# A change to a kernel

A Trainium2 kernel in raw Bass for eight cores. Each change is traced through the code before it is run; then its result is given, and at the end why.

## The inputs

From the reference program:

~~~python
D_MODEL = 2048
BATCH = 4
SEQ = 8192
DEPTH = 1
DEC_BATCH = 32
DEC_SEQ = 16
PAST_LEN = 2048
CHUNK = 64
N_LEFT_CHUNKS = 8
KV_WINDOW = N_LEFT_CHUNKS * CHUNK
BAND = KV_WINDOW + CHUNK
D_ATTN = D_MODEL // 2
N_HEADS_A = 8
HEAD_DIM = D_ATTN // N_HEADS_A
MAX_REL = 256
D_SGU = D_MODEL // 2
N_GROUPS_B = 8
GROUP_DIM_B = D_SGU // N_GROUPS_B
SGU_CHUNK = 128
D_FF = 5632
CONV_W = 3
EPS = 1e-6
SPLITS = (D_ATTN, 2 * D_ATTN, 3 * D_ATTN, 3 * D_ATTN + D_SGU, 3 * D_ATTN + 2 * D_SGU,
          3 * D_ATTN + 2 * D_SGU + D_MODEL)
D_IN = 3 * D_ATTN + 2 * D_SGU + 2 * D_MODEL
kernel_name = "hybrid_chunk_attn_sgu_convffn_step"
def setup_inputs(seed: int = 0) -> dict:
    key = jax.random.key(seed)
    ks = jax.random.split(key, 24)
    f32 = jnp.float32
    nrm = lambda k, shape, scale: jax.random.normal(k, shape, f32) * scale
    L = min(KV_WINDOW, PAST_LEN)
    return {
        "x_prompt": nrm(ks[0], (BATCH, SEQ, D_MODEL), 1.0),
        "x_sample": nrm(ks[1], (DEC_BATCH, DEC_SEQ, D_MODEL), 1.0),
        "cache_k": nrm(ks[2], (DEPTH, DEC_BATCH, L, N_HEADS_A, HEAD_DIM), 1.0),
        "cache_v": nrm(ks[3], (DEPTH, DEC_BATCH, L, N_HEADS_A, HEAD_DIM), 1.0),
        "cache_ffn_conv": nrm(ks[4], (DEPTH, DEC_BATCH, CONV_W - 1, 2 * D_FF), 1.0),
        "norm_mix_g": 1.0 + nrm(ks[5], (DEPTH, D_MODEL), 0.02),
        "w_in": nrm(ks[6], (DEPTH, D_MODEL, D_IN), D_MODEL ** -0.5),
        "rel_bias": nrm(ks[7], (DEPTH, N_HEADS_A, 2 * MAX_REL + 1), 0.5),
        "sgu_norm_g": 1.0 + nrm(ks[8], (DEPTH, D_SGU), 0.02),
        "w_s": nrm(ks[9], (DEPTH, N_GROUPS_B, SGU_CHUNK, SGU_CHUNK), SGU_CHUNK ** -0.5),
        "b_s": 1.0 + nrm(ks[10], (DEPTH, N_GROUPS_B, SGU_CHUNK), 0.1),
        "w_branch_a": nrm(ks[11], (DEPTH, D_ATTN, D_MODEL), D_ATTN ** -0.5),
        "w_branch_b": nrm(ks[12], (DEPTH, D_SGU, D_MODEL), D_SGU ** -0.5),
        "w_out": nrm(ks[13], (DEPTH, D_MODEL, D_MODEL), D_MODEL ** -0.5),
        "norm_ffn_g": 1.0 + nrm(ks[14], (DEPTH, D_MODEL), 0.02),
        "w_up": nrm(ks[15], (DEPTH, D_MODEL, 2 * D_FF), D_MODEL ** -0.5),
        "conv_w": nrm(ks[16], (DEPTH, CONV_W, 2 * D_FF), CONV_W ** -0.5),
        "conv_b": nrm(ks[17], (DEPTH, 2 * D_FF), 0.01),
        "w_down": nrm(ks[18], (DEPTH, D_FF, D_MODEL), D_FF ** -0.5),
        "norm_final_g": 1.0 + nrm(ks[19], (D_MODEL,), 0.02),
    }
~~~

## The kernel

This version passes the check below. Parts that the changes do not touch are left out, as marked.

~~~python
import numpy as np
import concourse.bass as bass
import concourse.mybir as mybir
from concourse.bass_utils import run_bass_kernel_spmd
F32 = mybir.dt.float32
BF16 = mybir.dt.bfloat16
AF = mybir.ActivationFunctionType
ALU = mybir.AluOpType
D = 2048
DIN = 9216
DFF = 5632
NH = 8
HALO = 576
NTOK = 4096
NSB = 64
NEXT = NSB + 2
WIDE = 512 + NEXT
NBLK = 144
BLOCKS = []
EPS = 1e-6
NEG = -30000.0
class _Op:
    __slots__ = ("eng", "fn", "idx", "deps", "signal", "sig_val", "dma_key", "dma_val", "waits", "gid", "total")
class Sched:
# ... lines 25 to 34 left out
        op.eng = eng
# ... lines 36 to 40 left out
        op.total = False
# ... lines 42 to 80 left out
    def op(self, eng, fn, reads=(), writes=()):
        return self._add(eng, fn, reads, writes)
    def dma(self, eng, out, in_, reads=(), writes=(), sem=None, total=False):
        self._dma_building = True
        op = self._add(eng, lambda e, out=out, in_=in_: e.dma_start(out=out, in_=in_), reads, writes)
        self._dma_building = False
        op.dma_key = sem
        op.total = total
        c = self.dma_cnt.get(sem, 0) + 1
        self.dma_cnt[sem] = c
        op.dma_val = 16 * c
        return op
    def finish(self, same_eng_dist=4):
# ... lines 94 to 114 left out
        for e in self.ENGS:
# ... lines 116 to 122 left out
            eng_sem[e] = nc.alloc_semaphore(f"s_{e}")
            print(f"[sched] {e}: {len(self.ops[e])} ops, {cnt} signals", flush=True)
        dma_sem = {k: nc.alloc_semaphore(f"d_{i}") for i, k in enumerate(self.dma_cnt)}
        print(f"[sched] {len(dma_sem)} dma sems", flush=True)
        for e in self.ENGS:
            waited = {}
            for op in self.ops[e]:
                req = {}
                for d in op.deps:
                    if d.dma_key is not None:
                        key = ("d", d.dma_key)
                        sem = dma_sem[d.dma_key]
                        val = d.dma_val
                    else:
                        key = ("e", d.eng)
                        sem = eng_sem[d.eng]
                        val = d.sig_val
                    if val > req.get(key, (None, 0))[1]:
                        req[key] = (sem, val)
                w = []
                for key, (sem, val) in req.items():
                    if val > waited.get(key, 0):
                        waited[key] = val
                        w.append((sem, val))
# ... lines 147 to 149 left out
        def run(e, eng):
            es = eng_sem[e]
            for op in self.ops[e]:
                for sem, val in op.waits:
                    eng.wait_ge(sem, val)
# ... lines 155 to 159 left out
            if e == "sp":
                for sem, val in final_waits:
                    eng.wait_ge(sem, val)
# ... lines 163 to 177 left out
    def tensor(self, name, shape, dt, off):
        return self.nc.alloc_sbuf_tensor_at(name, list(shape), dt, offset=self.base + off)
    def span(self, key, off, nb):
        assert 0 <= off and off + nb <= self.nbytes, (self.name, key, off, nb)
        self.cuts |= {off, off + nb}
        self.spans[key] = (off, off + nb)
    def keys(self, key):
        if self.marks is None:
            self.marks = sorted(self.cuts)
            self.memo = {}
        if key not in self.memo:
            a, b = self.spans[key]
            self.memo[key] = [(self.name, m) for m in self.marks if a <= m < b]
        return self.memo[key]
def build(n_main=8, do_ext=True):
    nc = bass.Bass("TRN2", target_bir_lowering=False)
    S = Sched(nc)
    BLOCKS.clear()
    def din(name, shape, dt=F32):
        return nc.dram_tensor(name, list(shape), dt, kind="ExternalInput").ap()
    def dout(name, shape):
        return nc.dram_tensor(name, list(shape), F32, kind="ExternalOutput").ap()
    def dscr(name, shape, dt=BF16):
        return nc.dram_tensor(name, list(shape), dt, kind="Internal").ap()
    xT_d = din("xT", [D, HALO + NTOK])
# ... lines 203 to 206 left out
    wblk_d = din("wblk", [NBLK, 128, 4096])
# ... lines 208 to 218 left out
    wscr = dscr("wscr", [NBLK, 128, 4096])
    tb_s = dscr("tb_s", [128, NH * 640], F32)
# ... lines 221 to 226 left out
    nvbs_d = dout("nvbs", [64, 1024])
# ... lines 228 to 230 left out
    RX = Region(nc, "RX", 32768)
# ... lines 232 to 234 left out
    xnH = RX.tensor("xnH_sb", [128, 16, HALO], BF16, 0)
# ... lines 236 to 239 left out
    VC = RX.tensor("VC_sb", [128, 4, 1024], BF16, 8192)
# ... lines 241 to 257 left out
    wbd = RX.tensor("wbd_sb", [128, NH, 64], BF16, o)
    RX.span("wbd", o, 1024)
    o += 1024
    pbN = RX.tensor("pbN_sb", [128, 512], BF16, o)
    RX.span("pbN", o, 1024)
# ... lines 263 to 268 stand in the diff
    for s_ in range(32):
        RA.span(("act", s_), ACTB * s_, ACTB)
    hst = RA.tensor("hst_sb", [128, 16, HALO], F32, 0)
    for k in range(16):
        RA.span(("hst", k), HALO * 4 * k, HALO * 4)
    OV = 24 * ACTB
    xst = RA.tensor("xst_sb", [128, 4, 512], F32, OV)
    for s_ in range(4):
# ... lines 277 to 281 left out
    for s_ in range(4):
        RA.span(("hx", s_), OV + 6912 + 288 * s_, 288)
        RA.span(("tas", s_), OV + 8064 + 256 * s_, 256)
    RT = Region(nc, "RT", 20608)
    TB = RT.tensor("TB_sb", [128, NH, 640], F32, 0)
# ... lines 287 to 298 left out
    tmpf = sb("tmpf_sb", [128, NTMP, 514], F32)
    NPB = 3
    pbf = sb("pbf_sb", [128, NPB, 512], BF16)
    NWB = 5
    wbuf = sb("wbuf_sb", [128, NWB, 4096], BF16)
# ... lines 304 to 308 left out
    onesb = sb("onesb_sb", [128, 128], BF16)
    honesb = sb("honesb_sb", [128, 128], BF16)
    onesD = sb("onesD_sb", [128, 128], BF16)
    hist = sb("hist_sb", [128, 88, 2], F32)
    cols = sb("cols_sb", [128, 64], F32)
    print("[build] sbuf bytes remaining", nc.sbuf_bytes_remaining, flush=True)
    ps = [nc.alloc_psum_tensor(f"ps{i}", [128, 512], F32) for i in range(8)]
    st = {"mm": 0, "tmp": 0, "pb": 0, "wb": 0, "ev": 0, "hx": 0, "col": 0, "su": 0}
    resv = set()
    def next_mm():
        while True:
            i = st["mm"] % 8
            st["mm"] += 1
            if i not in resv:
                return i
# ... lines 324 to 327 left out
    def next_pb():
        i = st["pb"] % NPB
        st["pb"] += 1
        return i
# ... lines 332 to 338 left out
    def A(s):
        return RA.keys(("act", s))
    def pk(b):
        return [("ps", b)]
    TBK = [RT.keys(("TB", h)) for h in range(NH)]
    TBALL = sum(TBK, [])
    def mm(b, out, lhsT, rhs, start, stop, reads, skip=False):
        S.op("pe", lambda e: e.matmul(out, lhsT, rhs, start=start, stop=stop, skip_group_check=skip),
             reads=reads, writes=pk(b))
    scr_idx = {}
    scr_state = {}
    wring = {"slots": [(wbuf[:, i, :], [("wb", i)], i) for i in range(NWB)]}
    def extra_slots(on):
        base = [(wbuf[:, i, :], [("wb", i)], i) for i in range(NWB)]
        if on:
            base += [(wx[i][:, :], RT.keys(("wx", i)), NWB + i) for i in range(2)]
# ... lines 355 to 367 stand in the diff
            scr_idx[rk] = len(scr_idx)
            assert scr_idx[rk] < NBLK
# ... lines 370 to 383 stand in the diff
        S.dma("sp", dst, src, reads=(), writes=keys, sem=("setup", st["su"]))
    for k in range(16):
        S.dma("sp", xT[:, k, :], xT_d[k * 128:(k + 1) * 128, HALO:HALO + 512], reads=(), writes=X(k), sem=("x", k))
    S.dma("sp", xTe[:], xe_d, reads=(), writes=sum([XE(k) for k in range(16)], []), sem="xe")
    setup_load(gcols[:], gcols_d, ["gcols"])
    for k in range(16):
        S.dma("sp", hst[:, k, :], xT_d[k * 128:(k + 1) * 128, 0:HALO], reads=(), writes=RA.keys(("hst", k)), sem=("hst", k))
# ... lines 391 to 396 left out
    def rkeys(c0, n):
        return [("rinv", v) for v in (False, True) if (c0 + n > 512 if v else c0 < 512)]
    class Stats:
        def __init__(self, sets, lag=2):
# ... lines 401 to 409 left out
        def chunk(self, si, src, keys, eng):
            c0, n = self.sets[si]
            p = next_pb()
            if eng == "act":
                S.op("act", lambda e: e.activation(pbf[:, p, 0:n], src, AF.Square), reads=keys, writes=[("pb", p)])
            else:
                S.op("dve", lambda e: e.tensor_tensor(pbf[:, p, 0:n], src, src, ALU.mult), reads=keys, writes=[("pb", p)])
            self.pend.append((si, p, n))
            while len(self.pend) > self.lag:
                self._mm()
# ... lines 420 to 467 left out
    S.dma("sp", tb_s, TB[:].rearrange("p h m -> p (h m)"), reads=TBALL, writes=["tb_s"], sem="tbst")
# ... lines 469 to 471 left out
    for g in range(NH):
        t = 4 + (g % 2)
        S.dma("sp", tmpf[:, t, 0:128], wsT_d[g], reads=(), writes=[("tmpf", t)], sem=("tmpf", t))
# ... lines 475 to 480 left out
    for s_ in range(4):
        S.dma("sp", wbd[16 * s_:16 * s_ + 16, :, 16 * s_:16 * s_ + 16], wsT[0:16, :, 0:16], reads=["wsT"] + KWBD,
              writes=[("wbdl", s_)], sem="wbdl", total=True)
# ... lines 484 to 497 left out
    def fm_group(nk, lhs_of, wkeys, rhs_of, rhs_keys, sets):
        banks = [next_mm() for _ in sets]
# ... lines 500 to 503 left out
    def xn_rhs(k, c0, n):
        return xn[:, k, c0:c0 + n]
    def xn_keys(k):
        return [("xn", k)]
    def act_rhs(slot_of):
# ... lines 509 to 515 stand in the diff
        for hf in range(2):
            b = next_mm()
            for k in range(16):
                wv, wk = wl[2 * hf + k // 8]
                mm(b, ps[b][0:nt, 0:512], lhs_of(k), wv[:, k % 8, :], k == 0, k == 15, wk + lhs_keys(k))
            t = next_tmp()
            ts.append(t)
            S.op("act", lambda e, b=b, t=t: e.activation(tmpf[0:nt, t, 0:512], ps[b][0:nt, 0:512], AF.Gelu),
                 reads=pk(b), writes=[("tmpf", t)])
            p = next_pb()
            S.op("dve", lambda e, t=t, p=p, hf=hf: e.scalar_tensor_tensor(
                pbf[0:nt, p, 0:512], tmpf[0:nt, t, 0:512], 1.0, tmpf[0:nt, t, 0:512], ALU.mult, ALU.mult,
                accum_out=cols[0:nt, c + hf:c + hf + 1]),
# ... lines 529 to 538 stand in the diff
                 reads=[("tmpf", t), ("cols", c + 3)], writes=dkeys(hf))
        if out_dram is not None:
            for hf in range(2):
                t = ts[hf]
                tg = next_tmp()
                S.dma("sp", tmpf[0:64, tg, 0:512], gsgu_d[hf * 512:hf * 512 + 512].partition_broadcast(64), reads=(),
                      writes=[("tmpf", tg)], sem=("tmpf", tg))
                S.op("dve", lambda e, t=t, tg=tg: e.scalar_tensor_tensor(tmpf[0:64, t, 0:512], tmpf[0:64, t, 0:512],
                                                                        cols[0:64, c + 3:c + 4], tmpf[0:64, tg, 0:512],
                                                                        ALU.mult, ALU.mult),
                     reads=[("tmpf", t), ("tmpf", tg), ("cols", c + 3)], writes=[("tmpf", t)])
                S.dma("act", out_dram[:, hf * 512:hf * 512 + 512], tmpf[0:64, t, 0:512], reads=[("tmpf", t)], writes=(),
                      sem=("tmpf", t))
# ... lines 552 to 563 stand in the diff
            for cc in range(2):
                c = c2 + cc
                banks = fm_group(16, lambda k: wv[:, k, cc * 128:(cc + 1) * 128], wk, xn_rhs, xn_keys, sets)
                for b, (c0, n) in zip(banks, sets):
                    S.op("act", lambda e, b=b, c0=c0, n=n, c=c: e.activation(act[:, 8 + c, c0:c0 + n], ps[b][:, 0:n], AF.Gelu),
                         reads=pk(b), writes=A(8 + c))
    def sgu_stage(first):
        for g in range(NH):
            b = next_mm()
            for j in range(4):
                mm(b, ps[b][:, j * 128:(j + 1) * 128], act[:, 16 + 2 * j + g // 4, (g % 4) * 128:(g % 4 + 1) * 128],
                   wsT[:, g, :], True, True, A(16 + 2 * j + g // 4) + ["wsT"])
            t = next_tmp()
            S.op("dve", lambda e, g=g, b=b, t=t: e.scalar_tensor_tensor(
                tmpf[:, t, 0:512].rearrange("p (j i) -> p j i", i=128), ps[b][:, 0:512].rearrange("p (j i) -> p j i", i=128),
                gcols[:, 48 + g:49 + g], BS[:, g, :].unsqueeze(1).to_broadcast([128, 4, 128]), ALU.mult, ALU.add),
                reads=pk(b) + ["BS", "gcols"], writes=[("tmpf", t)])
            S.op("dve", lambda e, g=g, t=t: e.tensor_tensor(act[:, 8 + g, 0:512], tmpf[:, t, 0:512], act[:, 8 + g, 0:512], ALU.mult),
                 reads=[("tmpf", t)] + A(8 + g), writes=A(8 + g))
            if first:
                b = next_mm()
                sl = slice((g % 4) * 128, (g % 4 + 1) * 128)
                mm(b, ps[b][:, 0:64], act[0:64, 24 + g // 4, sl], wbd[0:64, g, :], True, True,
                   A(24 + g // 4) + KWBD + [("wbdl", q) for q in range(4)])
                mm(b, ps[b][:, 64:66], act[:, 26 + g // 4, sl], wsT[:, g, 126:128], True, True, A(26 + g // 4) + ["wsT"])
                t = next_tmp()
                S.op("dve", lambda e, g=g, b=b, t=t: e.scalar_tensor_tensor(
                    tmpf[:, t, 0:64].rearrange("p (s i) -> p s i", i=16), ps[b][:, 0:64].rearrange("p (s i) -> p s i", i=16),
                    gcols[:, 48 + g:49 + g], BS[:, g, 0:16].unsqueeze(1).to_broadcast([128, 4, 16]), ALU.mult, ALU.add),
                    reads=pk(b) + ["BS", "gcols"], writes=[("tmpf", t)])
                S.op("dve", lambda e, g=g, b=b, t=t: e.scalar_tensor_tensor(
                    tmpf[:, t, 64:66], ps[b][:, 64:66], gcols[:, 48 + g:49 + g], BS[:, g, 126:128], ALU.mult, ALU.add),
                    reads=pk(b) + ["BS", "gcols"], writes=[("tmpf", t)])
                S.op("dve", lambda e, g=g, t=t: e.tensor_tensor(act[:, 8 + g, 512:WIDE], tmpf[:, t, 0:NEXT], act[:, 8 + g, 512:WIDE],
                                                                ALU.mult),
                     reads=[("tmpf", t)] + A(8 + g), writes=A(8 + g))
# ... lines 600 to 609 left out
    def evac_k(c, b, c0, n, slot0, out_kv):
        for kind, a, m, off in pieces(c0, n):
            if kind == "m":
                pos = slot0 * 128 + a
                copy_op(ev_eng(), KT[:, c, pos:pos + m], ps[b][:, off:off + m], pk(b), kt_keys(c, pos, m))
                if out_kv:
                    t = next_tmp()
                    copy_op("act", tmpf[:, t, 0:m], ps[b][:, off:off + m], pk(b), [("tmpf", t)])
                    S.dma("act", nk_d[c * 128:(c + 1) * 128, a:a + m], tmpf[:, t, 0:m], reads=[("tmpf", t)], writes=(),
                          sem=("tmpf", t))
            else:
# ... lines 621 to 623 left out
                S.dma("act", nks_d[c * 128:(c + 1) * 128, :], tmpf[:, t, 0:64], reads=[("tmpf", t)], writes=(), sem=("tmpf", t))
    def evac_kh(c, banks):
        copy_op("act", kx[:, c, :], ps[banks[0]][:, 0:64], pk(banks[0]), RX.keys("kx"))
        copy_op("dve", KT[:, c, 512:736], ps[banks[0]][:, 64:288], pk(banks[0]), kt_keys(c, 512, 224))
        copy_op("act", KT[:, c, 736:1024], ps[banks[1]][:, 0:288], pk(banks[1]), kt_keys(c, 736, 288))
    def v_block(wl, lhs_of, lhs_keys, nt, hf, dst, dkeys, out=None, eng=None, step=None):
        b = next_mm()
        for k in range(16):
            wv, wk = wl[k // 8]
# ... lines 633 to 637 left out
        if out is not None:
            t = next_tmp()
            copy_op("act", tmpf[0:n2, t, 0:512], ps[b][0:n2, 0:512], pk(b), [("tmpf", t)])
            S.dma("act", out, tmpf[0:n2, t, 0:512], reads=[("tmpf", t)], writes=(), sem=("tmpf", t))
# ... lines 642 to 645 left out
    def v_half(hf, slot0, first, out_kv):
        wl = v_loads(hf)
        cs = slice(hf * 512, hf * 512 + 512)
        for j in range(4):
            yield from v_block(wl, lambda k, j=j: xn[:, k, j * 128:(j + 1) * 128], xn_keys, 128, hf,
                               VR[:, slot0 + j, cs], [("VR", slot0 + j, hf)],
                               out=nv_d[j * 128:(j + 1) * 128, cs] if out_kv else None, step=True)
        if first:
            yield from v_block(wl, lambda k: xn[:, k, 512:WIDE], xn_keys, NEXT, hf, VS[0:64, cs], RX.keys("VS"),
                               out=nvs_d[:, cs], step=True)
            for j in range(4):
                yield from v_block(wl, lambda k, j=j: xnH[:, k, 64 + 128 * j:192 + 128 * j], lambda k: RX.keys(("xnH", k)), 128, hf,
                                   VR[:, 4 + j, cs], [("VR", 4 + j, hf)], step=True)
            yield from v_block(wl, lambda k: xnH[:, k, 0:64], lambda k: RX.keys(("xnH", k)), 64, hf, vx[0:64, cs],
                               RX.keys("vx"), step=True)
    def fm_steps(lhs_of, wk, sets, banks, rhs=xn_rhs, rkeys=xn_keys):
        for k in range(16):
            for b, (c0, n) in zip(banks, sets):
# ... lines 664 to 685 stand in the diff
    def gate_load(f2, which):
        c0 = (5120 if which == 0 else 7168) + f2 * 128
        return wload("w_in", 0, 16, c0, c0 + 256)
    def run_all(gen):
        for _ in gen:
            pass
    held = {}
    def gate_fill(fs, sets, wg):
        for f in fs:
            for which in range(2):
                wv, wk = wg[which]
                banks = [next_mm() for _ in sets]
                for b in banks:
                    resv.add(b)
                yield from fm_steps(lambda k: wv[:, k, (f % 2) * 128:(f % 2 + 1) * 128], wk, sets, banks)
                held[(f, which)] = banks
                yield
# ... lines 703 to 720 stand in the diff
            c0 = max(2 * kb, 2 * b0)
# ... lines 722 to 728 stand in the diff
        sbk = AT_S[n % 2]
        mm(sbk, ps[sbk][:, 0:nq], KT[:, h, sl * 128:(sl + 1) * 128], act[:, h, q0:q0 + nq], True, True, [("KT", h, sl)] + A(h))
        t = next_tmp()
        S.op("dve", lambda e: e.scalar_tensor_tensor(tmpf[:, t, 0:nq], ps[sbk][:, 0:nq], 60.0, TB[:, h, m0:m0 + nq],
                                                     ALU.min, ALU.add), reads=pk(sbk) + TBK[h], writes=[("tmpf", t)])
        p = next_pb()
        S.op("act", lambda e: e.activation(pbf[:, p, 0:nq], tmpf[:, t, 0:nq], AF.Exp), reads=[("tmpf", t)], writes=[("pb", p)])
        it["p"] = p
    def attn_back(it):
        h, sl, q0, nq, p = it["h"], it["sl"], it["q0"], it["nq"], it["p"]
        mm(AT_O, ps[AT_O][:, q0:q0 + nq], VR[:, sl, h * 128:(h + 1) * 128], pbf[:, p, 0:nq], it["first"], False,
# ... lines 740 to 791 stand in the diff
                cnt["end"] = True
            cnt["pulled"] += 1
        def after_item():
            cnt["items"] += 1
            want = total * cnt["items"] / 64
            while cnt["pulled"] < want and not cnt["end"]:
                pull()
# ... lines 799 to 805 stand in the diff
        for n in range(len(items) + LA):
            if n >= LA:
                attn_back(items[n - LA])
            if n < len(items):
                ready(items[n]["h"])
                attn_front(n, items[n])
            if n >= LA:
# ... lines 813 to 828 stand in the diff
                if r < 4:
                    mm(sb_, ps[sb_][:, cb:cb + 2], KT[:, h, (7 - r) * 128:(8 - r) * 128], act[:, h, 576:578], True, True,
                       [("KT", h, 7 - r)] + AQ[h])
                else:
                    mm(sb_, ps[sb_][0:64, cb:cb + 2], kx[:, h, :], act[:, h, 576:578], True, True, RX.keys("kx") + AQ[h])
        t = next_tmp()
        for r in range(5):
            np_ = 128 if r < 4 else 64
            m0 = 126 + 128 * r if r < 4 else 574
            S.op("dve", lambda e, r=r, np_=np_, m0=m0, t=t: e.scalar_tensor_tensor(
# ... lines 839 to 856 stand in the diff
                cb = r * 16 + h * 2
                if r < 4:
# ... lines 859 to 915 stand in the diff
            wa = wload("w_a", 0, 8, f2 * 128, (f2 + 2) * 128)
            wb = wload("w_b", 0, 8, f2 * 128, (f2 + 2) * 128)
            for cc in range(2):
                f = f2 + cc
                cs = slice(cc * 128, (cc + 1) * 128)
                tt = []
                for which, (wg, wbr, base) in enumerate(((wga, wa, 24), (wgb, wb, 8))):
                    wv, wk = wg
                    if (f, which) in held:
                        banks = held.pop((f, which))
                        for b in banks:
                            resv.discard(b)
                    else:
                        banks = fm_group(16, lambda k: wv[:, k, cs], wk, xn_rhs, xn_keys, sets)
# ... lines 930 to 934 left out
                    banks = fm_group(8, lambda k: vv[:, k, cs], vk, act_rhs(lambda k: base + k), lambda k: A(base + k), sets)
# ... lines 936 to 945 left out
    def out_proj(sets, first):
        stt = Stats([(0, 512), (512, NEXT)] if first else [(0, 512)])
        for c2 in range(0, 16, 2):
            wv, wk = wload("w_out", 0, 16, c2 * 128, (c2 + 2) * 128)
            for cc in range(2):
                c = c2 + cc
                banks = fm_group(16, lambda k: wv[:, k, cc * 128:(cc + 1) * 128], wk, act_rhs(mslot), lambda k: A(mslot(k)), sets)
# ... lines 953 to 990 left out
        kh, kt = RA.keys(("hx", i)), RA.keys(("tas", i))
# ... lines 992 to 1024 left out
    def ffn(sets, first, side):
# ... lines 1026 to 1030 left out
        for (ga0, ga1) in ((0, 6), (6, 11)):
# ... lines 1032 to 1068 left out
            for f2 in range(0, 16, 2):
                banks = [[next_mm() for _ in dsets] for _ in range(2)]
                for s0, s1 in halves:
                    wv, wk = wload("w_down", kc0 + s0, kc0 + s1, f2 * 128, (f2 + 2) * 128)
# ... lines 1073 to 1093 left out
    def final_out(i, first):
        for k in range(16):
# ... lines 1096 to 1098 left out
            S.dma("sp", y_d[k * 128:(k + 1) * 128, i * 512:(i + 1) * 512], xT[:, k, :], reads=X(k), writes=(), sem=("x", k))
        if first:
            for k in range(16):
                S.op("dve", lambda e, k=k: e.scalar_tensor_tensor(xTe[:, k, 0:NSB], xTe[:, k, 0:NSB], gcols[:, 32 + k:33 + k],
                                                                  rinv[:, 512:576], ALU.mult, ALU.mult),
                     reads=XE(k) + ["gcols", RI[1]], writes=XE(k))
            S.dma("sp", ys_d, xTe[:, :, 0:NSB], reads=sum([XE(k) for k in range(16)], []), writes=(), sem="ys")
            S.dma("sp", ncs_d, hsh[:].rearrange("p c s t -> p (c s t)"), reads=RA.keys("hsh"), writes=(), sem="ncs")
    def x_resid(i):
# ... lines 1108 to 1121 stand in the diff
            for k in range(16):
                s_ = load(k)
                stt.chunk(0, xst[:, s_, :], RA.keys(("xst", s_)), "act")
                if k % 2 == 1:
                    yield "up"
            yield "up"
            while True:
                r = yield "wait"
# ... lines 1130 to 1132 left out
        gen = up()
        next_k = {"k": 0}
        state = {"done": False}
        def side(what):
            if what == "up":
                if not state["done"] and next(gen) == "wait":
                    state["done"] = True
            elif what == "mid":
                while not state["done"]:
                    if next(gen) == "wait":
# ... lines 1143 to 1147 left out
            else:
                for _ in range(3):
# ... lines 1150 to 1153 left out
                    s_ = load(k)
                    S.op("dve", lambda e, k=k, s_=s_: e.scalar_tensor_tensor(
                        xn[:, k, 0:512], xst[:, s_, :], gcols[:, k:k + 1], rinv[:, 0:512], ALU.mult, ALU.mult),
                        reads=RA.keys(("xst", s_)) + ["gcols", RI[0]], writes=[("xn", k)])
        return side
    wl = None
# ... lines 1160 to 1182 stand in the diff
        final_out(i, first)
        if i + 1 < n_main:
            x_resid(i + 1)
    S.dma("sp", ncp_d, hist[:].rearrange("p c t -> p (c t)"), reads=[("hist", c) for c in range(88)], writes=(), sem="ncp")
    S.finish()
# ... lines 1188 to 1206 left out
def make_in_maps(inp, n_cores=8):
# ... lines 1208 to 1223 left out
    for i, (n, k0, k1, c0, c1) in enumerate(BLOCKS):
        nk, ncol = k1 - k0, c1 - c0
# ... lines 1226 to 1251 left out
        cc = cconv[4 * c:4 * c + 4].transpose(2, 0, 1).reshape(88, 128, 8)
# ... lines 1253 to 1285 left out
~~~

## The check

Each version is built for the chip and then run in the instruction-level simulator with its race detector on. The run must end, and the outputs must be finite and agree with the reference within bounds. A version can fail by a data race, a semaphore race, a deadlock, NaN or inf, wrong values, a read of memory that it has not written, or a refusal by the build. The simulator fills memory that was never written with NaN and refuses most reads of bytes that still belong to an earlier tile.

## Change 1, to the kernel above

~~~diff
--- before.py
+++ after.py
@@ -263,6 +263,9 @@
     o += 1024
     pbH = RX.tensor("pbH_sb", [128, 80], BF16, o)
     RX.span("pbH", o, 160)
+    o += 160
+    pbE = RX.tensor("pbE_sb", [128, 512], BF16, o)
+    RX.span("pbE", o, 1024)
     ACTB = WIDE * 2
     RA = Region(nc, "RA", 32 * ACTB)
     act = RA.tensor("act_sb", [128, 32, WIDE], BF16, 0)
@@ -355,13 +358,24 @@
         wring["slots"] = base
         st["wb"] = 0
     pend_store = []
+    def flush_stores(left):
+        while len(pend_store) > left:
+            bi, flat, wkeys, sid, rk, n = pend_store.pop(0)
+            S.dma("sp", wscr[bi, :, 0:n], flat, reads=wkeys, writes=[("scr",) + rk], sem=("wbst", sid))
+    def keeps(rk, bi, uses):
+        if uses == 0:
+            return (rk[0] == "w_in" and rk[3] < 5120) or bi % 4 == 0
+        if uses == 1:
+            return bi % 4 == 1 or bi % 8 == 3
+        return True
     def wload(tag, k0, k1, c0, c1):
         ap, wkeys, sid = wring["slots"][st["wb"] % len(wring["slots"])]
         st["wb"] += 1
         nk = k1 - k0
         ncol = c1 - c0
         assert nk * ncol <= 4096
-        flat = ap[:, 0:nk * ncol]
+        n = nk * ncol
+        flat = ap[:, 0:n]
         view = flat.rearrange("p (k c) -> p k c", c=ncol)
         rk = (tag, k0, k1, c0, c1)
         if rk not in scr_idx:
@@ -370,14 +384,16 @@
             BLOCKS.append(rk)
         bi = scr_idx[rk]
         uses = scr_state.get(rk, 0)
-        keep = uses == 1 or (uses == 0 and bi % 5 in (0, 2, 4))
-        if uses == 2:
-            S.dma("sp", flat, wscr[bi, :, 0:nk * ncol], reads=[("scr",) + rk], writes=wkeys, sem=("wb", sid))
+        flush_stores(1)
+        if uses == "kept":
+            S.dma("sp", flat, wscr[bi, :, 0:n], reads=[("scr",) + rk], writes=wkeys, sem=("wb", sid))
         else:
-            S.dma("pool", flat, wblk_d[bi, :, 0:nk * ncol], reads=(), writes=wkeys, sem=("wbc", sid))
-            if keep:
-                S.dma("sp", wscr[bi, :, 0:nk * ncol], flat, reads=wkeys, writes=[("scr",) + rk], sem=("wbst", sid))
-            scr_state[rk] = 2 if keep else 1
+            S.dma("pool", flat, wblk_d[bi, :, 0:n], reads=(), writes=wkeys, sem=("wbc", sid))
+            if keeps(rk, bi, uses):
+                pend_store.append((bi, flat, wkeys, sid, rk, n))
+                scr_state[rk] = "kept"
+            else:
+                scr_state[rk] = uses + 1
         return view, wkeys
     def setup_load(dst, src, keys):
         st["su"] += 1
@@ -509,7 +525,7 @@
         return lambda k, c0, n: act[:, slot_of(k), c0:c0 + n]
     def vb_loads():
         return [wload("w_in", 8 * q, 8 * q + 8, 4096 + 512 * hf, 4096 + 512 * hf + 512) for hf in range(2) for q in range(2)]
-    def vb_block(wl, lhs_of, lhs_keys, nt, dst, dkeys, out_dram=None):
+    def vb_block(wl, lhs_of, lhs_keys, nt, dst, dkeys, out_dram=None, by_act=False):
         c = 2 + 4 * (st["col"] % 12)
         st["col"] += 1
         ts = []
@@ -529,10 +545,16 @@
                 reads=[("tmpf", t)], writes=[("pb", p), ("cols", c + hf)])
         S.op("dve", lambda e: e.tensor_tensor(cols[0:nt, c + 2:c + 3], cols[0:nt, c:c + 1], cols[0:nt, c + 1:c + 2], ALU.add),
              reads=[("cols", c), ("cols", c + 1)], writes=[("cols", c + 2)])
-        S.op("dve", lambda e: e.tensor_scalar(cols[0:nt, c + 2:c + 3], cols[0:nt, c + 2:c + 3], 1.0 / 1024, EPS, ALU.mult, ALU.add),
-             reads=[("cols", c + 2)], writes=[("cols", c + 2)])
-        S.op("pool", lambda e: e.tensor_tensor(cols[0:nt, c + 3:c + 4], cols[0:nt, c + 2:c + 3], cols[0:nt, 1:2], ALU.pow),
-             reads=[("cols", c + 2), "cols"], writes=[("cols", c + 3)])
+        if by_act:
+            S.op("act", lambda e: e.activation(cols[0:nt, c + 3:c + 4], cols[0:nt, c + 2:c + 3], AF.Ln, bias=cols[0:nt, 0:1],
+                                               scale=1.0 / 1024), reads=[("cols", c + 2), "cols"], writes=[("cols", c + 3)])
+            S.op("act", lambda e: e.activation(cols[0:nt, c + 3:c + 4], cols[0:nt, c + 3:c + 4], AF.Exp, scale=-0.5),
+                 reads=[("cols", c + 3)], writes=[("cols", c + 3)])
+        else:
+            S.op("dve", lambda e: e.tensor_scalar(cols[0:nt, c + 2:c + 3], cols[0:nt, c + 2:c + 3], 1.0 / 1024, EPS, ALU.mult, ALU.add),
+                 reads=[("cols", c + 2)], writes=[("cols", c + 2)])
+            S.op("pool", lambda e: e.tensor_tensor(cols[0:nt, c + 3:c + 4], cols[0:nt, c + 2:c + 3], cols[0:nt, 1:2], ALU.pow),
+                 reads=[("cols", c + 2), "cols"], writes=[("cols", c + 3)])
         for hf in range(2):
             t = ts[hf]
             S.op("dve", lambda e, t=t, hf=hf: e.tensor_scalar(dst(hf), tmpf[0:nt, t, 0:512], cols[0:nt, c + 3:c + 4], None, ALU.mult),
@@ -552,12 +574,12 @@
     def vb_stage(first, wl):
         for j in range(4):
             vb_block(wl, lambda k, j=j: xn[:, k, j * 128:(j + 1) * 128], xn_keys, 128,
-                     lambda hf, j=j: act[:, 16 + 2 * j + hf, 0:512], lambda hf, j=j: A(16 + 2 * j + hf))
+                     lambda hf, j=j: act[:, 16 + 2 * j + hf, 0:512], lambda hf, j=j: A(16 + 2 * j + hf), by_act=first)
         if first:
             vb_block(wl, lambda k: xnH[:, k, 448:576], lambda k: RX.keys(("xnH", k)), 128,
-                     lambda hf: act[:, 26 + hf, 0:512], lambda hf: A(26 + hf))
+                     lambda hf: act[:, 26 + hf, 0:512], lambda hf: A(26 + hf), by_act=True)
             vb_block(wl, lambda k: xn[:, k, 512:WIDE], xn_keys, NEXT,
-                     lambda hf: act[0:NEXT, 24 + hf, 0:512], lambda hf: A(24 + hf), out_dram=nvbs_d)
+                     lambda hf: act[0:NEXT, 24 + hf, 0:512], lambda hf: A(24 + hf), out_dram=nvbs_d, by_act=True)
     def u_stage(sets):
         for c2 in range(0, 8, 2):
             wv, wk = wload("w_in", 0, 16, 3072 + c2 * 128, 3072 + (c2 + 2) * 128)
@@ -664,22 +686,15 @@
                 mm(b, ps[b][:, 0:n], lhs_of(k), rhs(k, c0, n), k == 0, k == 15, wk + rkeys(k))
             if k % 4 == 3 and k != 15:
                 yield
-    def qk_chunk(wv, wk, cc, c, kind, sets, slot0, out_kv, first):
-        lhs = lambda k: wv[:, k, cc * 128:(cc + 1) * 128]
+    def qk_chunk(wv, wk, cc, c, kind, sets, slot0, out_kv):
         banks = [next_mm() for _ in sets]
-        yield from fm_steps(lhs, wk, sets, banks)
+        yield from fm_steps(lambda k: wv[:, k, cc * 128:(cc + 1) * 128], wk, sets, banks)
         for b, (c0, n) in zip(banks, sets):
             if kind == "q":
                 evac_q(c, b, c0, n)
             else:
                 evac_k(c, b, c0, n, slot0, out_kv)
         yield
-        if kind == "k" and first:
-            hb = [next_mm(), next_mm()]
-            yield from fm_steps(lhs, wk, [(0, 288), (288, 288)], hb, rhs=lambda k, c0, n: xnH[:, k, c0:c0 + n],
-                                rkeys=lambda k: RX.keys(("xnH", k)))
-            evac_kh(c, hb)
-            yield
     def qk_load(kind, pr):
         c0 = (0 if kind == "q" else 1024) + pr * 256
         return wload("w_in", 0, 16, c0, c0 + 256)
@@ -703,18 +718,18 @@
     AT_S, AT_O, AT_D = (4, 5), 6, 7
     def ring_slot(b):
         return b % 8
-    def finish_head(T, o_ap, d_ap, dst, dkeys, view=None):
+    def finish_head(T, ob, db, dst, dkeys, view=None, eng="pool"):
         t = next_tmp()
         t2 = next_tmp()
         n = T
-        S.op("act", lambda e: e.activation(tmpf[:, t, 0:n], d_ap, AF.Ln), reads=pk(AT_D), writes=[("tmpf", t)])
-        S.op("act", lambda e: e.copy(tmpf[:, t2, 0:n], o_ap), reads=pk(AT_O), writes=[("tmpf", t2)])
+        S.op("act", lambda e: e.activation(tmpf[:, t, 0:n], ps[db][:, 0:n], AF.Ln), reads=pk(db), writes=[("tmpf", t)])
+        S.op("act", lambda e: e.copy(tmpf[:, t2, 0:n], ps[ob][:, 0:n]), reads=pk(ob), writes=[("tmpf", t2)])
         S.op("act", lambda e: e.activation(tmpf[:, t, 0:n], tmpf[:, t, 0:n], AF.Exp, scale=-1.0),
              reads=[("tmpf", t)], writes=[("tmpf", t)])
         a0, a1 = tmpf[:, t2, 0:n], tmpf[:, t, 0:n]
         if view is not None:
             a0, a1 = view(a0), view(a1)
-        S.op("pool", lambda e: e.tensor_tensor(dst, a0, a1, ALU.mult), reads=[("tmpf", t2), ("tmpf", t)], writes=dkeys)
+        S.op(eng, lambda e: e.tensor_tensor(dst, a0, a1, ALU.mult), reads=[("tmpf", t2), ("tmpf", t)], writes=dkeys)
     def attention_items(h, b0, masked_halo):
         items = []
         for kb in range(b0 - 4, b0 + 4):
@@ -722,7 +737,7 @@
             c1 = min(2 * kb + 9, 2 * (b0 + 4) - 1)
             items.append(dict(h=h, kb=kb, q0=64 * (c0 - 2 * b0), nq=64 * (c1 - c0 + 1), m0=64 * c0 - 128 * kb, sl=ring_slot(kb),
                               first=kb == b0 - 4, last=kb == b0 + 3, ones=honesb if masked_halo and kb < 0 else onesb,
-                              okey="honesb" if masked_halo and kb < 0 else "onesb"))
+                              okey="honesb" if masked_halo and kb < 0 else "onesb", eng="dve" if masked_halo else "pool"))
         return items
     def attn_front(n, it):
         h, sl, q0, nq, m0 = it["h"], it["sl"], it["q0"], it["nq"], it["m0"]
@@ -740,52 +755,8 @@
            [("VR", sl, h // 4), ("pb", p)], skip=True)
         mm(AT_D, ps[AT_D][:, q0:q0 + nq], it["ones"][:], pbf[:, p, 0:nq], it["first"], False, [it["okey"], ("pb", p)], skip=True)
         if it["last"]:
-            finish_head(512, ps[AT_O][:, 0:512], ps[AT_D][:, 0:512], act[:, 24 + h, 0:512], A(24 + h))
-    def attention_tile(b0, first, sets, out_kv):
-        resv.update([4, 5, 6, 7])
-        slot0 = ring_slot(b0)
-        run_all(v_half(0, slot0, first, out_kv))
-        wq = {}
-        state = {"have": set(), "v1": False}
-        def need(kind, pr):
-            if (kind, pr) not in wq:
-                wq[(kind, pr)] = qk_load(kind, pr)
-            return wq[(kind, pr)]
-        def chunk(kind, c):
-            wv, wk = need(kind, c // 2)
-            yield from qk_chunk(wv, wk, c % 2, c, kind, sets, slot0, out_kv, first)
-            state["have"].add((kind, c))
-        if first:
-            run_all(v_half(1, slot0, first, out_kv))
-            state["v1"] = True
-            for c in range(8):
-                run_all(chunk("k", c))
-            run_all(chunk("q", 0))
-        else:
-            run_all(chunk("q", 0))
-            run_all(chunk("k", 0))
-        nf = 1 if first else 2
-        def fillers():
-            order = [("k", c) for c in range(1, 8)] + [("q", c) for c in range(1, 8)]
-            for c in range(1, 4):
-                if not first:
-                    need("q", c // 2)
-                    yield from chunk("q", c)
-                    yield from chunk("k", c)
-                else:
-                    yield from chunk("q", c)
-            if not first:
-                yield from v_half(1, slot0, first, out_kv)
-                state["v1"] = True
-            for c in range(4, 8):
-                yield from chunk("q", c)
-                if not first:
-                    yield from chunk("k", c)
-            wg = [gate_load(0, 0), gate_load(0, 1)]
-            held["w"] = wg
-            yield from gate_fill(range(nf), sets, wg)
-        gen = fillers()
-        total = 7 * 4 + 2 * nf * 4 + (0 if first else 7 * 4 + 16)
+            finish_head(512, AT_O, AT_D, act[:, 24 + h, 0:512], A(24 + h), eng=it["eng"])
+    def attention_run(b0, first, gen, total, state, v1_late):
         cnt = {"pulled": 0, "items": 0, "end": False}
         def pull():
             if next(gen, "end") == "end":
@@ -799,7 +770,7 @@
         def ready(h):
             while not (("q", h) in state["have"] and ("k", h) in state["have"]):
                 pull()
-            while h >= 4 and not state["v1"]:
+            while h >= 4 and v1_late and not state["v1"]:
                 pull()
         items = sum([attention_items(h, b0, first) for h in range(NH)], [])
         LA = 2
@@ -813,16 +784,76 @@
                 after_item()
         while not cnt["end"]:
             pull()
-        if first:
-            ext_attention()
+    def qk_maker(sets, slot0, out_kv, state):
+        wq = {}
+        def chunk(kind, c):
+            if (kind, c // 2) not in wq:
+                wq[(kind, c // 2)] = qk_load(kind, c // 2)
+            wv, wk = wq[(kind, c // 2)]
+            yield from qk_chunk(wv, wk, c % 2, c, kind, sets, slot0, out_kv)
+            state["have"].add((kind, c))
+        return chunk, wq
+    def attention_tile(b0, sets, out_kv):
+        resv.update([4, 5, 6, 7])
+        slot0 = ring_slot(b0)
+        state = {"have": set(), "v1": False}
+        chunk, wq = qk_maker(sets, slot0, out_kv, state)
+        run_all(v_half(0, slot0, False, out_kv))
+        run_all(chunk("q", 0))
+        run_all(chunk("k", 0))
+        def fillers():
+            for c in range(1, 4):
+                yield from chunk("q", c)
+                yield from chunk("k", c)
+            yield from v_half(1, slot0, False, out_kv)
+            state["v1"] = True
+            for c in range(4, 8):
+                yield from chunk("q", c)
+                yield from chunk("k", c)
+            wg = [gate_load(0, 0), gate_load(0, 1)]
+            held["w"] = wg
+            yield from gate_fill(range(2), sets, wg)
+        attention_run(b0, False, fillers(), 7 * 8 + 16 + 16, state, True)
         resv.difference_update([4, 5, 6, 7])
-    def cache_load(s):
+    def kv_first(sets, state, chunk, wq):
+        for c0 in (0, 2):
+            for c in (c0, c0 + 1):
+                run_all(chunk("k", c))
+            if c0 == 2:
+                for c in range(4):
+                    run_all(k_halo(wq[("k", c // 2)], c))
+        for c in range(4, 8):
+            run_all(chunk("k", c))
+            run_all(k_halo(wq[("k", c // 2)], c))
+        for hf in range(2):
+            run_all(v_half(hf, 0, True, False))
+    def k_halo(w, c):
+        wv, wk = w
+        hb = [next_mm(), next_mm()]
+        yield from fm_steps(lambda k: wv[:, k, (c % 2) * 128:(c % 2 + 1) * 128], wk, [(0, 288), (288, 288)], hb,
+                            rhs=lambda k, c0, n: xnH[:, k, c0:c0 + n], rkeys=lambda k: RX.keys(("xnH", k)))
+        evac_kh(c, hb)
+        yield
+    def attention_first(sets, state, chunk):
+        resv.update([4, 5, 6, 7])
+        run_all(chunk("q", 0))
+        def fillers():
+            for c in range(1, 8):
+                yield from chunk("q", c)
+            yield from ext_steps()
+        attention_run(0, True, fillers(), 7 * 4 + 10, state, False)
+        resv.difference_update([4, 5, 6, 7])
+    def k_cache_load(s):
         S.dma("pool", KC[:], ckT_d[s].rearrange("h d k -> d h k"), reads=(), writes=RX.keys("KC"), sem="KC")
+    def v_cache_load(s):
         S.dma("pool", VC[:], cv_d[s].rearrange("(b p) f -> p b f", p=128), reads=(), writes=RX.keys("VC"), sem="VC")
-    def ext_attention():
+    def ext_steps():
         AQ = [A(h) for h in range(NH)]
-        cache_load(0)
-        sb_ = AT_S[0]
+        AO = sum([A(24 + h) for h in range(NH)], [])
+        KH, KN = RX.keys("pbH"), RX.keys("pbN")
+        k_cache_load(0)
+        v_cache_load(0)
+        sb_ = next_mm()
         for r in range(5):
             for h in range(NH):
                 cb = r * 16 + h * 2
@@ -839,18 +870,18 @@
                 tmpf[0:np_, t, r * 16:r * 16 + 16].rearrange("p (h i) -> p h i", i=2),
                 ps[sb_][0:np_, r * 16:r * 16 + 16].rearrange("p (h i) -> p h i", i=2), 60.0, TB[0:np_, :, m0:m0 + 2],
                 ALU.min, ALU.add), reads=pk(sb_) + TBALL, writes=[("tmpf", t)])
-        KH = RX.keys("pbH")
         S.op("act", lambda e, t=t: e.activation(pbH[:, 0:64], tmpf[:, t, 0:64], AF.Exp), reads=[("tmpf", t)], writes=KH)
         S.op("act", lambda e, t=t: e.activation(pbH[0:64, 64:80], tmpf[0:64, t, 64:80], AF.Exp), reads=[("tmpf", t)], writes=KH)
-        sn = AT_S[1]
+        sn = next_mm()
         for h in range(NH):
             mm(sn, ps[sn][0:64, 0:512].rearrange("p (s h i) -> p h s i", h=NH, i=16)[:, h], kTs[:, h, :],
                act[:, h, 512:576].rearrange("p (s i) -> p s i", i=16), True, True, RX.keys("kTs") + AQ[h])
         t = next_tmp()
         S.op("dve", lambda e, t=t: e.scalar_tensor_tensor(tmpf[0:64, t, 0:512], ps[sn][0:64, 0:512], 60.0, TBn[0:64, :], ALU.min, ALU.add),
              reads=pk(sn) + KTBN, writes=[("tmpf", t)])
-        KN = RX.keys("pbN")
         S.op("act", lambda e, t=t: e.activation(pbN[0:64, :], tmpf[0:64, t, 0:512], AF.Exp), reads=[("tmpf", t)], writes=KN)
+        yield
+        ob, db = next_mm(), next_mm()
         first = True
         for r in range(5):
             for h in range(NH):
@@ -859,57 +890,58 @@
                     lv, pv, kv = VR[:, 7 - r, h * 128:(h + 1) * 128], pbH[:, cb:cb + 2], [("VR", 7 - r, h // 4)]
                 else:
                     lv, pv, kv = vx[0:64, h * 128:(h + 1) * 128], pbH[0:64, cb:cb + 2], RX.keys("vx")
-                mm(AT_O, ps[AT_O][:, h * 2:h * 2 + 2], lv, pv, first, False, kv + KH, skip=True)
+                mm(ob, ps[ob][:, h * 2:h * 2 + 2], lv, pv, first, False, kv + KH, skip=True)
                 first = False
         for r in range(5):
             np_ = 128 if r < 4 else 64
-            mm(AT_D, ps[AT_D][:, 0:16], onesb[0:np_, :], pbH[0:np_, r * 16:r * 16 + 16], r == 0, False, ["onesb"] + KH, skip=True)
-        AO = sum([A(24 + h) for h in range(NH)], [])
-        finish_head(16, ps[AT_O][:, 0:16], ps[AT_D][:, 0:16], act[:, 24:32, 576:578], AO,
-                    view=lambda a: a.rearrange("p (h i) -> p h i", i=2))
+            mm(db, ps[db][:, 0:16], onesb[0:np_, :], pbH[0:np_, r * 16:r * 16 + 16], r == 0, False, ["onesb"] + KH, skip=True)
+        finish_head(16, ob, db, act[:, 24:32, 576:578], AO, view=lambda a: a.rearrange("p (h i) -> p h i", i=2), eng="dve")
+        yield
         for s in range(4):
-            if s > 0:
-                cache_load(s)
-            sk = AT_S[s % 2]
+            sk = next_mm()
             for kt in range(4):
                 for h in range(NH):
                     cb = kt * 128 + h * 16
                     mm(sk, ps[sk][:, cb:cb + 16], KC[:, h, kt * 128:(kt + 1) * 128], act[:, h, 512 + 16 * s:528 + 16 * s], True, True,
                        RX.keys("KC") + AQ[h])
+            if s < 3:
+                k_cache_load(s + 1)
             t = next_tmp()
             for kt in range(4):
                 S.op("dve", lambda e, kt=kt, t=t, sk=sk: e.scalar_tensor_tensor(
                     tmpf[:, t, kt * 128:kt * 128 + 128].rearrange("p (h i) -> p h i", i=16),
                     ps[sk][:, kt * 128:kt * 128 + 128].rearrange("p (h i) -> p h i", i=16), 60.0,
                     TB[:, :, 512 - 128 * kt:528 - 128 * kt], ALU.min, ALU.add), reads=pk(sk) + TBALL, writes=[("tmpf", t)])
-            p = next_pb()
-            S.op("act", lambda e, p=p, t=t: e.activation(pbf[:, p, 0:512], tmpf[:, t, 0:512], AF.Exp), reads=[("tmpf", t)],
-                 writes=[("pb", p)])
+            KE = RX.keys("pbE")
+            S.op("act", lambda e, t=t: e.activation(pbE[:, 0:512], tmpf[:, t, 0:512], AF.Exp), reads=[("tmpf", t)], writes=KE)
+            yield
+            ob, db = next_mm(), next_mm()
             first = True
             for kt in range(5):
                 for h in range(NH):
                     if kt < 4:
-                        lv, pv = VC[:, kt, h * 128:(h + 1) * 128], pbf[:, p, kt * 128 + h * 16:kt * 128 + h * 16 + 16]
-                        rk = RX.keys("VC") + [("pb", p)]
+                        lv, pv = VC[:, kt, h * 128:(h + 1) * 128], pbE[:, kt * 128 + h * 16:kt * 128 + h * 16 + 16]
+                        rk = RX.keys("VC") + KE
                     else:
                         lv, pv = VS[0:64, h * 128:(h + 1) * 128], pbN[0:64, s * 128 + h * 16:s * 128 + h * 16 + 16]
                         rk = RX.keys("VS") + KN
-                    mm(AT_O, ps[AT_O][:, h * 16:h * 16 + 16], lv, pv, first, False, rk, skip=True)
+                    mm(ob, ps[ob][:, h * 16:h * 16 + 16], lv, pv, first, False, rk, skip=True)
                     first = False
             for kt in range(5):
                 if kt < 4:
-                    mm(AT_D, ps[AT_D][:, 0:128], onesb[:], pbf[:, p, kt * 128:kt * 128 + 128], kt == 0, False,
-                       ["onesb", ("pb", p)], skip=True)
+                    mm(db, ps[db][:, 0:128], onesb[:], pbE[:, kt * 128:kt * 128 + 128], kt == 0, False, ["onesb"] + KE, skip=True)
                 else:
-                    mm(AT_D, ps[AT_D][:, 0:128], onesb[0:64, :], pbN[0:64, s * 128:s * 128 + 128], False, False, ["onesb"] + KN,
-                       skip=True)
-            finish_head(128, ps[AT_O][:, 0:128], ps[AT_D][:, 0:128], act[:, 24:32, 512 + 16 * s:528 + 16 * s], AO,
-                        view=lambda a: a.rearrange("p (h i) -> p h i", i=16))
+                    mm(db, ps[db][:, 0:128], onesb[0:64, :], pbN[0:64, s * 128:s * 128 + 128], False, False, ["onesb"] + KN, skip=True)
+            if s < 3:
+                v_cache_load(s + 1)
+            finish_head(128, ob, db, act[:, 24:32, 512 + 16 * s:528 + 16 * s], AO,
+                        view=lambda a: a.rearrange("p (h i) -> p h i", i=16), eng="dve")
+            yield
     def mslot(f):
         return f if f < 8 else 8 + f
     def merge(sets):
         for f2 in range(0, 16, 2):
-            if f2 == 0:
+            if "w" in held:
                 wga, wgb = held.pop("w")
             else:
                 wga, wgb = gate_load(f2, 0), gate_load(f2, 1)
@@ -1108,14 +1140,14 @@
         for k in range(16):
             S.dma("sp", xT[:, k, :], xT_d[k * 128:(k + 1) * 128, HALO + 512 * i:HALO + 512 * (i + 1)], reads=(), writes=X(k),
                   sem=("x", k))
-    def next_norm(i, nst):
+    def next_norm(i, nst, queue):
         col = HALO + 512 * i
         cnt = {"n": 0}
         def load(k):
             s_ = cnt["n"] % nst
             cnt["n"] += 1
-            S.dma("pool", xst[:, s_, :], xT_d[k * 128:(k + 1) * 128, col:col + 512], reads=(), writes=RA.keys(("xst", s_)),
-                  sem=("xst", s_))
+            S.dma(queue, xst[:, s_, :], xT_d[k * 128:(k + 1) * 128, col:col + 512], reads=(), writes=RA.keys(("xst", s_)),
+                  sem=("xst", queue, s_))
             return s_
         def up():
             stt = Stats([(0, 512)])
@@ -1160,23 +1192,30 @@
     for i in range(n_main):
         first = i == 0
         sets = XS0 if first else XS
-        if wl is None:
-            wl = vb_loads()
-        if i == 1:
-            S.dma("sp", TB[:].rearrange("p h m -> p (h m)"), tb_s, reads=["tb_s"], writes=TBALL, sem="tbst")
-        vb_stage(first, wl)
-        u_stage(sets)
-        sgu_stage(first)
-        attention_tile(4 * i, first, sets, i == n_main - 1)
         if first:
+            state = {"have": set(), "v1": True}
+            chunk, wq = qk_maker(sets, 0, False, state)
+            kv_first(sets, state, chunk, wq)
+            vb_stage(first, vb_loads())
+            u_stage(sets)
+            sgu_stage(first)
+            attention_first(sets, state, chunk)
             for k in range(16):
                 S.dma("sp", xT[:, k, :], xT_d[k * 128:(k + 1) * 128, HALO:HALO + 512], reads=(), writes=X(k), sem=("x", k))
             S.dma("sp", xTe[:], xe_d, reads=(), writes=sum([XE(k) for k in range(16)], []), sem="xe")
+        else:
+            vb_stage(first, wl)
+            if i == 1:
+                for h in range(NH):
+                    S.dma("act", TB[:, h, :], tb_s[:, h * 640:(h + 1) * 640], reads=["tb_s"], writes=TBK[h], sem=("tbl", h))
+            u_stage(sets)
+            sgu_stage(first)
+            attention_tile(4 * i, sets, i == n_main - 1)
         merge(sets)
         if first:
             S.dma("sp", hsh[:], cconv_d.rearrange("p (c s t) -> p c s t", s=4, t=2), reads=(), writes=RA.keys("hsh"), sem="hsh")
         out_proj(sets, first)
-        side = next_norm(i + 1, 2 if first else 4) if i + 1 < n_main else (lambda what: None)
+        side = next_norm(i + 1, 2 if first else 4, "act" if i < 3 else "pool") if i + 1 < n_main else (lambda what: None)
         stt = ffn(sets, first, side)
         wl = vb_loads() if i + 1 < n_main else None
         stt.end()
~~~

### Trace

1. The hunks in order.
- A new span `pbE`, 1024 bytes in region RX, after `pbH`.
- `flush_stores`, `keeps` and `pend_store`: scratch stores of weight blocks become deferred. This touches `wscr`, the `wbuf`/`wx` slots and semaphores `("wbst", sid)`.
- `wload`: calls `flush_stores(1)`, pushes instead of storing, and counts `uses` up to "kept".
- `vb_block`: `by_act` replaces the pool `pow` with two activations on `cols`.
- `qk_chunk`: the halo part moves to `k_halo`.
- `finish_head`: bank numbers and an engine become parameters.
- `attention_tile` is split into `attention_run`, `attention_first` and `kv_first`.
- `ext_attention` becomes the generator `ext_steps`, with banks from `next_mm` and probabilities in `pbE`.
- `merge`: takes held gates only if present.
- `next_norm`: queue "act" or "pool", semaphore `("xst", queue, s_)`.
- Main loop: reordered first tile; `TB` reload on the act queue, one DMA per head.

2. `pbE`: does RX still hold it? `pbH` ends at `o + 160`, and `span` asserts the range against 32768 bytes. The starting `o` is in left-out lines, so the sum cannot be formed. Growth is 1024 bytes. The key is written by the Exp before both matmul groups read it, and the next `s` rewrites it through the same key. Nothing here points to failure.

3. `by_act`: act reads `cols[0:nt, c + 2:c + 3]`, written by the dve add under key `("cols", c + 2)`. Column 0 is used as the Ln bias under key "cols". Its contents are set in left-out lines, while column 1 is the old exponent. If column 0 holds EPS, the result is exp(-0.5 ln(x/1024 + EPS)), the wanted value. The operand forms are legal for ScalarE: the Trainium skill's ScalarE page gives `func(scale * in + bias)` with a per-partition bias pointer.

4. First-tile order: do V, vb and Q still find their inputs? `kv_first` reads `xn` and `xnH`, filled before the loop. K blocks sit in the weight ring: pairs 0 and 1 occupy two slots while four halos run, and with five slots neither is overwritten. `vx`, `kx`, `VS` and `VR` are written before `attention_first`. The act slots 24–27 used by vb are read by `sgu_stage` before the attention heads write 24+h. These are ordered by keys.

5. `ext_steps`: banks 4–7 are in `resv`, so `next_mm` gives 0–3. The generator runs after all q chunks, and no other filler is interleaved with it. `ob` and `db` are taken after the yield and consumed before the next. K of sample `s + 1` is loaded after the last matmul that reads `KC`, and V after the last that reads `VC`; `RX.keys` order both. `finish_head` on dve writes SBUF from two SBUF tiles. This closes.

6. `merge`: tile 0 has no "w" in `held`, so it calls `gate_load` for f2 = 0. Later tiles pop once, then load. The `held` banks are empty in tile 0, so `fm_group` runs. `next_norm`'s semaphores are split by queue, so a slot's two queues do not share a count. `TB` per-head loads carry `TBK[h]` keys and read `tb_s`. These close.

7. Deferred stores. Question: is each block stored before its slot is reloaded? `while len(pend_store) > left` with left = 1 always leaves one entry pending until a further push. Tile 0, by the printed loops: K 0–3, V 4–7, vb 8–11, u 12–15, q 16–19, all kept, since `rk[3] < 5120`. Then come gates and branches with `bi % 4 == 0`. Block 20 is pushed; 24 is pushed four loads later; load 25 calls `flush_stores(1)` and registers 20's store before its own DMA is added. With five slots, 25 reuses 20's slot, so the store is just in time by program order. This middle case holds.

8. End of tile 0. The last pushed block, call it L, is the last index with `bi % 4 == 0`; it stays pending. The next loads are `vb_loads()` (four), `u_stage` (four), V (four), q and k (eight). All are w_in columns below 5120, already "kept", and none pushes. About twenty loads follow with `len(pend_store)` equal to 1, so no flush occurs. The ring of five base slots turns over several times; if L sat in a `wx` slot, the `TB` reload in RT may cover it instead. The next push is a gate with `uses == 1`. Gates start at 20, so block 21 has `bi % 4 == 1` and pushes. The following load stores `flat` of L's slot, which by then holds other bytes, into `wscr[bi, :, 0:n]` of L.

9. Is that a race? The store is registered with `reads=wkeys` at its late point, so it waits for the newest writer of the slot. It is ordered, but it carries the wrong contents. In tile 1, L is "kept" and is fetched from `wscr`, so one down-projection block is wrong.

10. The far end. In tile 2 `uses == 2` makes `keeps` return True, so every remaining block is pushed and marked "kept". From tile 3 on, all blocks are "kept" and nothing pushes. The last block pushed in tile 2 remains the single pending entry for the rest of the build: `flush_stores(1)` does not release it, and the diff adds no call with 0. Left-out lines are unchanged and cannot call a function that did not exist. In tile 3 `S.dma("sp", flat, wscr[bi, :, 0:n], ...)` reads that block's scratch row, with no store ever issued. `n_main` is 8 by default, so tile 3 runs.

11. What the read yields: `wscr` is "Internal" DRAM with no initial contents, and the simulator fills such memory with NaN. The block then enters matmuls as weights, so every output column it feeds becomes NaN from tile 3 through tile 7, in `y_d`. The wrong block of step 8 is also certain but stays hidden behind finite numbers until the comparison.

12. Weighing. The orderings in attention and normalisation hold on the printed lines. The two faults in `pend_store` are certain on every schedule: one stores a block after its slot was reused, the other never stores a block that is later read. The forecast is NaN reaching the output from the unstored scratch block. An explicit complaint about never-written memory, or plain wrong values if fewer tiles are run, are the near alternatives.

Verdict before the run: it produces NaN or inf (chance of passing: 5 in 100).

### Result

The version produced NaN or inf.

~~~text
NonfiniteError: wscr has 327680 nan elements, 100%
~~~

## Trying a fix

Step 10 found it. The 327680 NaN elements are 128 partitions of n = 2560, ten k-chunks by 256 columns; that fits a second-group w_down block, likely tile 2's last push. Stores must age per load, which also mends step 8; `st["wb"] = 0` needs a flush beforehand.

~~~diff
--- before.py
+++ after.py
@@ -353,4 +353,5 @@
     wring = {"slots": [(wbuf[:, i, :], [("wb", i)], i) for i in range(NWB)]}
     def extra_slots(on):
+        flush_stores(0)
         base = [(wbuf[:, i, :], [("wb", i)], i) for i in range(NWB)]
         if on:
@@ -361,6 +362,8 @@
     def flush_stores(left):
         while len(pend_store) > left:
-            bi, flat, wkeys, sid, rk, n = pend_store.pop(0)
-            S.dma("sp", wscr[bi, :, 0:n], flat, reads=wkeys, writes=[("scr",) + rk], sem=("wbst", sid))
+            item = pend_store.pop(0)
+            if item is not None:
+                bi, flat, wkeys, sid, rk, n = item
+                S.dma("sp", wscr[bi, :, 0:n], flat, reads=wkeys, writes=[("scr",) + rk], sem=("wbst", sid))
     def keeps(rk, bi, uses):
         if uses == 0:
@@ -386,4 +389,5 @@
         uses = scr_state.get(rk, 0)
         flush_stores(1)
+        pend_store.append(None)
         if uses == "kept":
             S.dma("sp", flat, wscr[bi, :, 0:n], reads=[("scr",) + rk], writes=wkeys, sem=("wb", sid))
@@ -391,5 +395,5 @@
             S.dma("pool", flat, wblk_d[bi, :, 0:n], reads=(), writes=wkeys, sem=("wbc", sid))
             if keeps(rk, bi, uses):
-                pend_store.append((bi, flat, wkeys, sid, rk, n))
+                pend_store[-1] = (bi, flat, wkeys, sid, rk, n)
                 scr_state[rk] = "kept"
             else:
~~~

Every load now adds one entry, so a store is registered at the second load after its own, before a ring of five turns over. The flush in `extra_slots` covers the restart at slot 0. Tile 2's last block is stored during tile 3's first loads, and no SBUF or semaphore is added. The risk is a second fault in the reordered first tile or in column 0 of `cols`, which the NaN may have hidden. Chance of passing: 87 in 100.

The patched version passed the check.

The run confirms that the NaN is gone and the outputs agree; it was not run on a chip. This cures the fault: each load ages the list, so a store leaves at the latest at the second load after its own. The flush in `extra_slots` may issue up to two stores early; no run tested that hunk alone. The ten k-chunks rest on the left-out `halves`. A `flush_stores(0)` after `ffn` is another place, resting on left-out slot switches.

## Why change 1 failed

The rule is the code's: a block marked "kept" must be stored before it is fetched, and its store must be registered before its slot is reloaded. `scr_state` promises the first at the push, while `flush_stores(1)` let an entry leave only after a newer push. Before the change the store was issued in the same `wload`, which kept both. A chip would be harmed as well: it would multiply by whatever that DRAM held.

The trace in hindsight. The forecast of NaN from the unstored block was right, and step 10 decided it. The whole-block count in the message settles that cause over step 8's stale block, which would hold other weights.

Steps 11 and 12 carry the NaN on to `y_d`; the message names `wscr`, so the error was raised on the scratch row and not on an output. Step 3 rested on unseen column 0 of `cols`, and step 2 on an unseen `o`; the patched version passed with both unchanged.

The second fault, a stale store of L in step 8, is real by the code; it recurs for the last push of tile 1. The patched version lacks it: an entry is stored at the latest at the second load after its own, before five slots come round. No run showed whether the stale store alone gave wrong values.

To carry over. When a change defers stores in a list, check what releases the last entry once pushes stop, and that each entry is stored before its slot is reloaded and before its copy is fetched.
